# A change to a kernel

A Trainium2 kernel in raw Bass. Each change is traced through the code before it is run; then its result is given, and at the end why.

## The inputs

From the reference program:

~~~python
D_MODEL = 1024
BATCH = 1
SEQ = 512
DEPTH = 1
DEC_BATCH = 8
DEC_SEQ = 1
PAST_LEN = 4096
PAGE_SIZE = 128
N_HEADS = 8
N_KV_HEADS = 2
HEAD_DIM = 64
Q_GROUP = N_HEADS // N_KV_HEADS
WINDOW = 128
ATT_BLOCK = WINDOW
ATT_W = N_HEADS * HEAD_DIM
KV_W = N_KV_HEADS * HEAD_DIM
POOL_WINDOWS = (2, 4, 8, 16)
POOL_GROUPS = 4
POOL_W = D_MODEL // 2
POOL_GC = POOL_W // POOL_GROUPS
POOL_HIST = max(POOL_WINDOWS) - 1
IN_W = ATT_W + 2 * KV_W + POOL_W + 2 * D_MODEL
PEER_HEADS = 8
PEER_NKEYS = 128
PEER_EXPERTS = PEER_NKEYS * PEER_NKEYS
PEER_DQ = 256
PEER_TOPK = 16
PEER_BLOCK = 128
NORM_EPS = 1e-6
kernel_name = 'hybrid_swa_pool_peer_step'
_drawn_inputs = setup_inputs
def setup_inputs(seed: int = 0):
    key = jax.random.key(seed)
    ks = jax.random.split(key, 24)
    def nrm(k, shape, scale=1.0):
        return jax.random.normal(k, shape, jnp.float32) * scale
    win_buf = min(WINDOW, PAST_LEN)
    L = DEPTH
    return {
        'x_prompt': nrm(ks[0], (BATCH, SEQ, D_MODEL)),
        'x_sample': nrm(ks[1], (DEC_BATCH, DEC_SEQ, D_MODEL)),
        'cache_k': nrm(ks[2], (L, DEC_BATCH, win_buf, N_KV_HEADS, HEAD_DIM)),
        'cache_v': nrm(ks[3], (L, DEC_BATCH, win_buf, N_KV_HEADS, HEAD_DIM)),
        'state_pool': nrm(ks[4], (L, DEC_BATCH, POOL_HIST, POOL_W)),
        'c_prompt': nrm(ks[5], (BATCH, D_MODEL)),
        'c_sample': nrm(ks[6], (DEC_BATCH, D_MODEL)),
        'norm1_g': 1.0 + nrm(ks[7], (L, D_MODEL), 0.1),
        'norm2_g': 1.0 + nrm(ks[8], (L, D_MODEL), 0.1),
        'w_ada': nrm(ks[9], (L, D_MODEL, 6 * D_MODEL), 0.5 * D_MODEL ** -0.5),
        'b_ada': nrm(ks[10], (L, 6 * D_MODEL), 0.02),
        'w_in': nrm(ks[11], (L, D_MODEL, IN_W), D_MODEL ** -0.5),
        'q_norm_g': 1.0 + nrm(ks[12], (L, HEAD_DIM), 0.1),
        'k_norm_g': 1.0 + nrm(ks[13], (L, HEAD_DIM), 0.1),
        'attn_sinks': nrm(ks[14], (L, N_HEADS), 0.5),
        'w_pool': nrm(ks[15], (L, POOL_GROUPS, POOL_GC, POOL_GC), POOL_GC ** -0.5),
        'pool_scale': 1.0 + nrm(ks[16], (L, POOL_W), 0.1),
        'w_branch_attn': nrm(ks[17], (L, ATT_W, D_MODEL), ATT_W ** -0.5),
        'w_branch_pool': nrm(ks[18], (L, POOL_W, D_MODEL), POOL_W ** -0.5),
        'w_out': nrm(ks[19], (L, D_MODEL, D_MODEL), D_MODEL ** -0.5),
        'peer_wq': nrm(ks[20], (L, D_MODEL, PEER_HEADS * PEER_DQ), D_MODEL ** -0.5),
        'peer_subkeys': nrm(ks[21], (L, PEER_HEADS, 2, PEER_NKEYS, PEER_DQ // 2), (PEER_DQ // 2) ** -0.5),
        'peer_u': nrm(ks[22], (L, PEER_EXPERTS, D_MODEL), D_MODEL ** -0.5),
        'peer_v': nrm(ks[23], (L, PEER_EXPERTS, D_MODEL), PEER_HEADS ** -0.5),
    }
def setup_inputs(seed=0):
    import zlib
    import numpy as np
    out = dict(_drawn_inputs(seed))
    spreads = {}
    factors = {'norm2_g': 2.747, 'q_norm_g': 8.0, 'attn_sinks': 28.285, 'pool_scale': 3.144}
    for name, (base, spread) in spreads.items():
        noise = np.random.default_rng([zlib.crc32(name.encode()), seed]).standard_normal(out[name].shape)
        drawn = base * np.exp(spread * noise) if base else spread * noise
        out[name] = __import__('jax').numpy.asarray(drawn.astype(out[name].dtype))
    for name, factor in factors.items():
        out[name] = (out[name] * factor).astype(out[name].dtype)
    return out
~~~

## The kernel

This version passes the check below. Parts that the changes do not touch are left out, as marked.

~~~python
import numpy as np
import concourse.bass as bass
from concourse import mybir
F32 = mybir.dt.float32
I32 = mybir.dt.int32
U32 = mybir.dt.uint32
ALU = mybir.AluOpType
ACT = mybir.ActivationFunctionType
X = mybir.AxisListType.X
P = 128
D = 1024
C = D // P
T = 512
NB = T // P
S = 8
TT = T + S
HEADS, KV, HD = 8, 2, 64
G = HEADS // KV
WIN = 128
PG = 4
POOL_WINDOWS = (2, 4, 8, 16)
HIST = 15
PW = PG * P
PH = 8
TOPK = 16
NK = 128
SLOTS = PH * TOPK
EPS = 1e-6
NEG = -1e30
BANKS = 8
CHUNK = 8 * 512
RING = 3
GS = 4
TURN = 4
K_ID = 0
K_BIAS = K_ID + P
K_OWN = K_BIAS + HEADS * 2 * P
K_FIRST = K_OWN + PG * P
K_PREV = K_FIRST + PG * P
K_POOLS = K_PREV + PG * P
K_IOTA = K_POOLS + PG * S
K_BIASS = K_IOTA + TOPK
K_END = K_BIASS + KV * (WIN + 1)
# ... lines 44 to 67 left out
def bank_plan():
    plan = [(("vecT",), "A"), (("cT",), "A")]
# ... lines 70 to 78 left out
    def scores(b):
        return [(("s", b, j), "V") for j in range(G)]
    def values(b):
        halves = (1,) if b == 0 else (0, 1)
        return [k for kv in range(KV) for k in [(("pt", b, kv, h), "A") for h in halves] + [(("o", b, kv), "A")]]
# ... lines 84 to 93 left out
    plan += [(("ada", i), "V") for i in range(6, 12)]
    plan += [(("skT", i), "A") for i in range(4)]
    plan += [(("ss", 2), "V"), (("sss", 2), "V")]
    plan += [(("g2b", i), "A") for i in range(2)] + [(("g2n", i), "A") for i in range(2)]
    for m in range(16):
        if m % 4 == 0:
            plan += [(("pqs", m // 4), "A")]
# ... lines 101 to 118 left out
def decoder_layer(nc, x_prompt, x_sample, cache_k, cache_v, state_pool, c_prompt, c_sample, norm1_g,
# ... lines 120 to 122 left out
    plan = bank_plan()
# ... lines 124 to 131 left out
    def sem(name):
        return nc.alloc_semaphore(name)
# ... lines 134 to 136 left out
    windows_stored, y_stored = sem("windows_stored"), sem("y_stored")
# ... lines 138 to 144 left out
    best_ready, best_exp_ready, routed, gates_ready = sem("best_ready"), sem("best_exp_ready"), sem("routed"), sem("gates_ready")
    u_landed = [sem(f"u_landed_half{i}") for i in range(2)]
    v_landed = [sem(f"v_landed_half{i}") for i in range(2)]
    pad_ready = sem("pad_ready")
    u_used, v_used, idx_copied = sem("u_used"), sem("v_used"), sem("idx_copied")
    gelu_done, coef_ready, diag_ready = sem("gelu_done"), sem("coef_ready"), sem("diag_ready")
    sum_read, x1_rows_ready, y_ready = sem("sum_read"), sem("x1_rows_ready"), sem("y_ready")
    AR = 53200
    arena = nc.alloc_sbuf_tensor("arena", [P, AR], F32)
    top = [0]
    def at(off, n, a=None):
        v = arena[:, off:off + n]
        return v if a is None else v.rearrange("p (a b) -> p a b", a=a)
    def take(n):
        top[0] += n
        assert top[0] <= AR, top[0]
        return top[0] - n
    kc = at(take(K_END), K_END)
    ident = kc[:, K_ID:K_ID + P]
# ... lines 164 to 167 left out
    mods = at(take(48 * 9), 48 * 9, 48)
# ... lines 169 to 172 left out
    xT = at(take(C * TT), C * TT, C)
# ... lines 174 to 206 left out
    sk_rows, skT = at(o_sk, 2048, 16), at(o_sk + 2048, 2048, 16)
    sc = at(take(5 * 16 * NK), 5 * 16 * NK, 80)
    h2n = at(take(5 * D), 5 * D, 5)
    g2b, g2n = at(take(D), D), at(take(D), D)
    o_diag = take(2 * GS * P)
    diags = at(o_diag, 2 * GS * P, 2 * GS)
    pq, pqs = at(o_diag, 1024, 2), at(take(4 * S), 4 * S)
    eidx = at(take(5 * SLOTS), 5 * SLOTS, 5).bitcast(I32)
    best = at(take(5 * SLOTS), 5 * SLOTS, 5)
    r_in, r_cut = at(take(2 * NK), 2 * NK, 2), at(take(2 * NK), 2 * NK, 2)
    r_val = at(take(2 * TOPK), 2 * TOPK, 2)
    r_idx = at(take(2 * TOPK), 2 * TOPK, 2).bitcast(U32)
    r_idxf = at(take(2 * TOPK), 2 * TOPK, 2)
    r_cand, r_cand2 = at(take(TOPK * TOPK), TOPK * TOPK, TOPK), at(take(TOPK * TOPK), TOPK * TOPK)
    r_best = at(take(TOPK), TOPK)
    r_pos = at(take(TOPK), TOPK).bitcast(U32)
    r_half = at(take(2 * TOPK), 2 * TOPK, 2).bitcast(U32)
    r_halff = at(take(2 * TOPK), 2 * TOPK, 2)
    r_hot = at(take(2 * TOPK * TOPK), 2 * TOPK * TOPK, 2 * TOPK)
    r_pick = at(take(2 * TOPK), 2 * TOPK, 2)
    r_e = at(take(TOPK), TOPK)
    r_max, r_sum = at(take(PH), PH), at(take(PH), PH)
    zeros = at(take(P), P)
    y_rows = at(take(D), D)
    acts, gelus, coefs = (at(take(2 * GS), 2 * GS, 2) for _ in range(3))
    pool_pad = at(take(1), 1)
    idx_now = at(take(2 * GS), 2 * GS, 2).bitcast(I32)
    u_rows = [at(o_ring + i * D, D) for i in range(2 * GS)]
    v_rows = [at(o_ring + (2 * GS + i) * D, D) for i in range(2 * GS)]
    assert 4 * GS * D <= RING * CHUNK + 4096
    psum = nc.alloc_psum_tensor("psum", [P, BANKS, 512], F32)
    def bank(key):
        return psum[:, order[key] % BANKS, :]
    def wait_filled(eng, key):
        eng.wait_ge(bank_filled, order[key] + 1)
    def wait_emptied(eng, key):
        eng.wait_ge(emptied_by_act if taker[key] == "A" else emptied_by_dve, turn[key])
    def cols(b):
        return slice(b * P, (b + 1) * P) if b < NB else slice(T, TT)
    def rows(b):
        return P if b < NB else S
    last = plan[-1][0]
    N_SMALL = 11
    STEPS = SLOTS // GS
    AHEAD = 2
# ... lines 252 to 254 left out
    def _(sp):
        for b in range(NB):
            sp.dma_start(xnat[:, b, :], x_prompt[0, b * P:(b + 1) * P, :]).then_inc(x_loaded, 16)
        sp.dma_start(xnat[0:S, NB, :], x_sample[:, 0, :]).then_inc(x_loaded, 16)
        win = w_in[0].rearrange("(k p) n -> p k n", p=P)
        wad = w_ada[0].rearrange("(k p) n -> p k n", p=P)
        wqd = peer_wq[0].rearrange("(k p) n -> p k n", p=P)
        starts = {"q": (0, 512), "kv": (512, 256), "p": (768, 512)}
        for i, (key, _) in enumerate(chunks):
            if i >= RING:
                wait_filled(sp, chunks[i - RING][1])
            r = ring[i % RING]
            wide = r.rearrange("p (k n) -> p k n", k=8)
            if key[0] == "ada":
                src, dst = wad[:, :, key[1] * 512:(key[1] + 1) * 512], wide
            elif key[0] in starts:
                c0, n = starts[key[0]]
                src, dst = win[:, :, c0:c0 + n], wide[:, :, 0:n]
            elif key[0] == "gate":
                c0 = 1280 + key[1] * 512
                src, dst = win[:, :, c0:c0 + 512], wide
            elif key[0] == "wq":
                src, dst = wqd[:, :, key[1] * 512:(key[1] + 1) * 512], wide
            elif key[0] == "wo":
                src, dst = w_out[0].rearrange("(k p) n -> p k n", p=P)[:, :, key[1] * 512:(key[1] + 1) * 512], wide
            elif key[0] == "wb":
                src, dst = w_branch_pool[0].rearrange("(k p) n -> p k n", p=P), r.rearrange("p (k n) -> p k n", k=4)
            else:
                dst = r.rearrange("p (k n) -> p k n", k=4)
                for kv in range(KV):
                    half = w_branch_attn[0, kv * G * HD:(kv + 1) * G * HD, :].rearrange("(j e) n -> e j n", j=G)
                    sp.dma_start(dst[kv * HD:(kv + 1) * HD], half).then_inc(w_loaded[i % RING], 8 * 2)
                continue
            sp.dma_start(dst, src).then_inc(w_loaded[i % RING], 16)
        for b in range(NB + 1):
            sp.wait_ge(y_ready, b + 1)
            dst = y_prompt[0, b * P:(b + 1) * P, :] if b < NB else y_sample[:, 0, :]
            sp.dma_start(dst, y_rows[0:rows(b), :]).then_inc(y_stored, 16)
        sp.wait_ge(y_stored, 16 * (NB + 1))
    def slot_rounds(i):
        n = 0
        for j in range(i % RING, i + 1, RING):
            n += 2 if chunks[j][0] == ("wa",) else 1
        return 16 * n
    @block.gpsimd
    def _(pool):
        pool.dma_start(c9[0:1, :], c_prompt).then_inc(c_loaded, 16)
        pool.dma_start(c9[1:9, :], c_sample).then_inc(c_loaded, 16)
        pool.dma_start(kc, consts).then_inc(consts_loaded, 16)
        pool.dma_start(vec68[0:48, :], b_ada[0].rearrange("(a b) -> a b", b=P)).then_inc(small_loaded, 16)
        pool.dma_start(vec68[48:56, :], norm1_g[0].rearrange("(a b) -> a b", b=P)).then_inc(small_loaded, 16)
        pool.dma_start(vec68[56:64, :], norm2_g[0].rearrange("(a b) -> a b", b=P)).then_inc(small_loaded, 16)
        pool.dma_start(vec68[64:68, :], pool_scale[0].rearrange("(a b) -> a b", b=P)).then_inc(small_loaded, 16)
        pool.dma_start(gqk[:, 0, :], q_norm_g[0:1, :].broadcast_to((P, HD))).then_inc(small_loaded, 16)
        pool.dma_start(gqk[:, 1, :], k_norm_g[0:1, :].broadcast_to((P, HD))).then_inc(small_loaded, 16)
        pool.dma_start(sinks, attn_sinks[0:1, :].broadcast_to((P, HEADS))).then_inc(small_loaded, 16)
        for kv in range(KV):
            pool.dma_start(sinks4[0:G, kv:kv + 1],
                           attn_sinks[0, kv * G:(kv + 1) * G].rearrange("(j o) -> j o", o=1), allow_slow_non_contiguous=True).then_inc(small_loaded, 16)
        pool.dma_start(wpool, w_pool[0].rearrange("g c e -> c g e")).then_inc(small_loaded, 16)
        pool.dma_start(k0[0:S, :], cache_k[0, :, 0].rearrange("b h e -> b (h e)")).then_inc(small_loaded, 16)
        pool.wait_ge(qk_normed, 1)
        pool.dma_start(k_win_p[0, 0].rearrange("t h e -> t (h e)"), zqk[:, NB - 1, 512:640]).then_inc(windows_stored, 16)
        pool.dma_start(v_win_p[0, 0].rearrange("t h e -> t (h e)"), zv[:, NB - 1, :]).then_inc(windows_stored, 16)
        pool.dma_start(pool_p[0, 0], zp[P - HIST:P, NB - 1, :]).then_inc(windows_stored, 16)
        wait_filled(pool, ("d", 1))
        pool.dma_start(pext[0:HIST * S, :], state_pool[0].rearrange("b r c -> r b c")).then_inc(tail_loaded, 16)
        pool.dma_start(pext[HIST * S:P, :], zp[0:S, NB, :]).then_inc(tail_loaded, 16)
        pool.wait_ge(tail_loaded, 32)
        pool.dma_start(pool_s[0].rearrange("b r c -> r b c"), pext[S:P, :]).then_inc(windows_stored, 16)
        wait_filled(pool, ("o", NB - 1, 1))
        for cache, tile, new in ((cache_k, ktile, zqk[0:S, NB, 512:640]), (cache_v, vtile, zv[0:S, NB, :])):
            pool.dma_start(tile[0:WIN - 1], cache[0, :, 1:WIN].rearrange("b s h e -> s b (h e)")).then_inc(cache_loaded, 16)
            pool.dma_start(tile[WIN - 1:WIN], new).then_inc(cache_loaded, 16)
        pool.wait_ge(cache_loaded, 64)
        pool.dma_start(k_win_s[0].rearrange("b s h e -> s b (h e)"), ktile).then_inc(windows_stored, 16)
        pool.dma_start(v_win_s[0].rearrange("b s h e -> s b (h e)"), vtile).then_inc(windows_stored, 16)
        wait_filled(pool, ("ys",))
        pool.dma_start(v0[0:1], cache_v[0:1, :, 0].rearrange("o b h e -> o b (h e)")).then_inc(oldest_v_loaded, 16)
        wait_emptied(pool, ("ABs",))
        pool.dma_start(sk_rows, peer_subkeys[0].rearrange("h c n e -> n (h c) e")).then_inc(subkeys_loaded, 16)
        wait_filled(pool, last)
        pool.memset(pool_pad, 0.0).then_inc(pad_ready, 1)
        pool.wait_ge(pad_ready, 1)
        for b in range(NB + 1):
            R = rows(b)
            pool.wait_ge(routed, b + 1)
            with pool.Fori(0, STEPS // TURN) as it:
                for k in range(TURN):
                    n, half = it * TURN + (b * STEPS + k), k % 2
                    pool.wait_ge(u_used, n + 1)
                    pool.wait_ge(v_used, n + 1)
                    pool.tensor_copy(idx_now[0:R, half, :],
                                     eidx[0:R, b, bass.ds(it * (TURN * GS) + k * GS, GS)]).then_inc(idx_copied, 1)
                    pool.wait_ge(idx_copied, n + 1)
                    pool.tensor_tensor(pool_pad, pool_pad, pool_pad, ALU.mult)
                    for table, buf, landed in ((peer_u, u_rows, u_landed), (peer_v, v_rows, v_landed)):
                        for i in range(GS):
                            pool.indirect_dma_start(
                                out=buf[half * GS + i][0:R, :], out_offset=None, in_=table[0],
                                in_offset=bass.IndirectOffsetOnAxis(ap=idx_now[0:R, half, i:i + 1], axis=0),
                            ).then_inc(landed[half], 16)
        pool.wait_ge(windows_stored, 16 * 6)
    @block.scalar
    def _(act):
        def empty(key, ops):
            wait_filled(act, key)
            for n, (out, in_, f, kw) in enumerate(ops):
                ins = act.activation(out, in_, f, **kw)
            ins.then_inc(emptied_by_act, 1)
        def copy(key, out, in_, f=ACT.Copy, **kw):
            empty(key, [(out, in_, f, kw)])
        act.wait_ge(c_loaded, 32)
# ... lines 368 to 400 left out
        def exps(b):
            lo = P if b == 0 else 0
            act.wait_ge(max_ready, b + 1)
            for h in range(HEADS):
                act.activation(sS[b % 2][:, h, lo:], sS[b % 2][:, h, lo:], ACT.Exp, bias=nmax[:, h:h + 1],
                               accum_out=ssum[:, h:h + 1])
            act.activation(ssink, ssink, ACT.Exp).then_inc(exps_ready, 1)
# ... lines 408 to 416 left out
        def pooled(b):
            copy(("d", b), dT[:, :, cols(b)], bank(("d", b)).rearrange("p (a b) -> p a b", a=PG))
# ... lines 419 to 439 left out
        src = bank(("pts",))
        empty(("pts",), [(pTs[:, 0:64], src[:, 0:64], ACT.Copy, {}), (pTs[0:1, 64:128], src[0:1, 64:128], ACT.Copy, {})])
        copy(("os",), attT[:, :, T:TT], bank(("os",))[:, 0:32].rearrange("p (b j) -> p j b", j=G))
        act.wait_ge(x1_ready, 1)
        act.activation(squares, xT, ACT.Square).then_inc(squares_ready, 1)
        for i in range(4):
            copy(("skT", i), skT[:, 4 * i:4 * i + 4, :], bank(("skT", i)).rearrange("p (a b) -> p a b", a=4))
        wait_emptied(act, ("sss", 2))
        act.activation(root, msq, ACT.Sqrt).then_inc(root_ready, 1)
        for i in range(2):
            copy(("g2b", i), g2b[:, i * 512:(i + 1) * 512], bank(("g2b", i)))
        for i in range(2):
            copy(("g2n", i), g2n[0:S, i * 512:(i + 1) * 512], bank(("g2n", i))[0:S])
        for m in range(16):
            if m % 4 == 0:
                if m:
# ... lines 456 to 460 left out
        for b in range(NB + 1):
            for i in range(2):
                copy(("h2n", b, i), h2n[0:rows(b), b, i * 512:(i + 1) * 512], bank(("h2n", b, i))[0:rows(b)])
        def gate_exp(b):
            act.wait_ge(best_ready, b + 1)
            act.activation(best[0:rows(b), b, :], best[0:rows(b), b, :], ACT.Exp).then_inc(best_exp_ready, 1)
        gate_exp(0)
        for b in range(NB + 1):
            R = rows(b)
            with act.Fori(0, STEPS // TURN) as it:
                for k in range(TURN):
                    n, half = it * TURN + (b * STEPS + k), k % 2
                    act.wait_ge(u_used, n + 1 + AHEAD)
                    act.activation(gelus[0:R, half, :], acts[0:R, half, :], ACT.Gelu_apprx_tanh).then_inc(gelu_done, 1)
                    act.wait_ge(coef_ready, n + 1)
                    act.wait_ge(v_used, n + 1)
                    for i in range(GS):
                        ins = act.activation(diags[0:R, half * GS + i, 0:R], ident[0:R, 0:R], ACT.Copy,
                                             scale=coefs[0:R, half, i:i + 1])
                    ins.then_inc(diag_ready, 1)
            if b < NB:
                gate_exp(b + 1)
    @block.vector
    def _(dve):
        steps = [0, None]
        def link(ins):
            if steps[1] is not None:
                dve.drain()
                return
            ins.then_inc(dve_step, 1)
            steps[0] += 1
            dve.wait_ge(dve_step, steps[0])
# ... lines 493 to 495 left out
        def mean_squares(n):
            wait_filled(dve, ("ss", n))
            dve.tensor_scalar(msq[:, 0:T], bank(("ss", n)), 1.0 / D, EPS, ALU.mult, ALU.add).then_inc(emptied_by_dve, 1)
            wait_filled(dve, ("sss", n))
            dve.tensor_scalar(msq[:, T:TT], bank(("sss", n))[:, 0:S], 1.0 / D, EPS, ALU.mult, ALU.add).then_inc(emptied_by_dve, 1)
        def ada(i):
            wait_filled(dve, ("ada", i))
            bias = vecT[:, 4 * i:4 * i + 4].unsqueeze(2).broadcast_to((P, 4, 9))
            dve.tensor_tensor(mods[:, 4 * i:4 * i + 4, :], bank(("ada", i))[:, 0:36].rearrange("p (a b) -> p a b", a=4),
                              bias, ALU.add).then_inc(emptied_by_dve, 1)
# ... lines 506 to 541 left out
        def scores(b):
            lo = P if b == 0 else 0
            if b >= 2:
                wait_filled(dve, ("pt", b - 2, 1, 1))
            for j in range(G):
                wait_filled(dve, ("s", b, j))
                dve.scalar_tensor_tensor(sS[b % 2][:, 2 * j:2 * j + 2, lo:], bank(("s", b, j)).rearrange("p (v s) -> p v s", v=KV)[:, :, lo:],
                                         HD ** -0.5, bias[:, 2 * j:2 * j + 2, lo:], ALU.mult, ALU.add).then_inc(emptied_by_dve, 1)
        def maxima(b):
            lo = P if b == 0 else 0
            wait_emptied(dve, ("s", b, G - 1))
            link(dve.tensor_reduce(nmax, sS[b % 2][:, :, lo:], X, ALU.max))
            link(dve.tensor_tensor(nmax, nmax, sinks, ALU.max))
            link(dve.tensor_scalar(nmax, nmax, -1.0, None, ALU.mult))
            dve.tensor_tensor(ssink, sinks, nmax, ALU.add).then_inc(max_ready, 1)
        def probabilities(b):
            lo = P if b == 0 else 0
            dve.wait_ge(exps_ready, b + 1)
            link(dve.tensor_tensor(srec, ssum, ssink, ALU.add))
            link(dve.reciprocal(srec, srec))
            s = sS[b % 2][:, :, lo:]
            dve.tensor_tensor(s, s, srec.unsqueeze(2).broadcast_to((P, HEADS, 2 * P - lo)), ALU.mult).then_inc(probs_ready, 1)
# ... lines 564 to 601 left out
            dve.tensor_tensor(mT[:, n, 0:T], bank(("A", n)), ga[:, n, 0:T], ALU.mult).then_inc(emptied_by_dve, 1)
# ... lines 603 to 625 left out
        scv = sc.rearrange("p (b m) n -> p b m n", b=5)
        for m in range(16):
            if m % 4 == 0:
                wait_filled(dve, ("scs", m // 4))
                dve.tensor_copy(scv[0:S, NB, m:m + 4, :], bank(("scs", m // 4))[0:S].rearrange("p (a b) -> p a b", a=4)).then_inc(emptied_by_dve, 1)
            if m:
                wait_filled(dve, ("sc", m - 1))
                dve.tensor_copy(scv[:, 0:NB, m - 1, :], bank(("sc", m - 1)).rearrange("p (a b) -> p a b", a=NB)).then_inc(emptied_by_dve, 1)
        wait_filled(dve, ("sc", 15))
        dve.tensor_copy(scv[:, 0:NB, 15, :], bank(("sc", 15)).rearrange("p (a b) -> p a b", a=NB)).then_inc(emptied_by_dve, 1)
        wait_emptied(dve, ("sc", 15))
        link(dve.memset(zeros, 0.0))
        dve.memset(u_rows[0][:, 0:1], 0.0).then_inc(u_used, AHEAD)
        dve.wait_ge(u_used, AHEAD)
        iota = kc[:, K_IOTA:K_IOTA + TOPK]
        def top16(R, values, index, src, cut):
            link(dve.max(values[:, 0:8], src))
            link(dve.max_index(index[:, 0:8], values[:, 0:8], src))
            link(dve.match_replace(cut, values[:, 0:8], src, -3e38))
            link(dve.max(values[:, 8:16], cut))
            link(dve.max_index(index[:, 8:16], values[:, 8:16], cut))
        def route(b, h):
            R = rows(b)
            link(dve.tensor_copy(r_in[0:R], scv[0:R, b, bass.ds(h * 2, 2), :]))
            for c in range(2):
                top16(R, r_val[0:R, c, :], r_idx[0:R, c, :], r_in[0:R, c, :], r_cut[0:R, c, :])
            link(dve.tensor_copy(r_idxf[0:R], r_idx[0:R]))
            link(dve.tensor_tensor(r_cand[0:R], r_val[0:R, 0, :].unsqueeze(2).broadcast_to((R, TOPK, TOPK)),
                                   r_val[0:R, 1, :].unsqueeze(1).broadcast_to((R, TOPK, TOPK)), ALU.add))
            flat = r_cand[0:R].rearrange("p a b -> p (a b)")
            top16(R, r_best[0:R], r_pos[0:R], flat, r_cand2[0:R])
            link(dve.tensor_copy(best[0:R, b, bass.ds(h * TOPK, TOPK)], r_best[0:R]))
            link(dve.tensor_scalar(r_half[0:R, 0, :], r_pos[0:R], 4, None, ALU.logical_shift_right))
            link(dve.tensor_scalar(r_half[0:R, 1, :], r_pos[0:R], 15, None, ALU.bitwise_and))
            link(dve.tensor_copy(r_halff[0:R], r_half[0:R]))
            hot = r_hot[0:R].rearrange("p (c k) i -> p c k i", c=2)
            link(dve.tensor_tensor(r_hot[0:R], r_halff[0:R].rearrange("p c k -> p (c k)").unsqueeze(2).broadcast_to((R, 2 * TOPK, TOPK)),
                                   iota[0:R].unsqueeze(1).broadcast_to((R, 2 * TOPK, TOPK)), ALU.is_equal))
            link(dve.tensor_tensor(hot, hot, r_idxf[0:R].unsqueeze(2).broadcast_to((R, 2, TOPK, TOPK)), ALU.mult))
            link(dve.tensor_reduce(r_pick[0:R].rearrange("p c k -> p (c k)"), r_hot[0:R], X, ALU.add))
            link(dve.scalar_tensor_tensor(r_e[0:R], r_pick[0:R, 0, :], float(NK), r_pick[0:R, 1, :], ALU.mult, ALU.add))
            link(dve.tensor_copy(eidx[0:R, b, bass.ds(h * TOPK, TOPK)], r_e[0:R]))
        def softmax_begin(b):
            R = rows(b)
            v = best[0:R, b, :].rearrange("p (h k) -> p h k", h=PH)
            link(dve.tensor_copy(r_max[0:R].unsqueeze(2), v[:, :, 0:1]))
            dve.tensor_tensor(v, v, r_max[0:R].unsqueeze(2).broadcast_to((R, PH, TOPK)), ALU.subtract).then_inc(best_ready, 1)
            dve.nop().then_inc(routed, 1)
        def softmax_end(b):
            R = rows(b)
            v = best[0:R, b, :].rearrange("p (h k) -> p h k", h=PH)
            dve.wait_ge(best_exp_ready, b + 1)
            link(dve.tensor_reduce(r_sum[0:R], v, X, ALU.add))
            link(dve.reciprocal(r_sum[0:R], r_sum[0:R]))
            link(dve.tensor_tensor(v, v, r_sum[0:R].unsqueeze(2).broadcast_to((R, PH, TOPK)), ALU.mult))
        def loop(count, body):
            with dve.Fori(0, count) as it:
                steps[1] = it
                body(it)
            steps[1] = None
        loop(PH, lambda it: route(0, it))
        softmax_begin(0)
        softmax_end(0)
        for b in range(NB + 1):
            R = rows(b)
            def one_turn(it):
                for k in range(TURN):
                    n, half = it * TURN + (b * STEPS + k), k % 2
                    dve.wait_ge(u_landed[half], it * (TURN // 2 * GS * 16) + (b * STEPS // 2 + k // 2 + 1) * GS * 16)
                    for i in range(GS):
                        rows_i = u_rows[half * GS + i][0:R, :]
                        ins = dve.tensor_tensor_reduce(rows_i, rows_i, h2n[0:R, b, :], 1.0, 0.0,
                                                       ALU.mult, ALU.add, acts[0:R, half, i:i + 1])
                    ins.then_inc(u_used, 1)
                    if k == 0 and b < NB:
                        route(b + 1, it)
                    dve.wait_ge(gelu_done, n + 1)
                    dve.tensor_tensor(coefs[0:R, half, :], gelus[0:R, half, :],
                                      best[0:R, b, bass.ds(it * (TURN * GS) + k * GS, GS)], ALU.mult).then_inc(coef_ready, 1)
            loop(STEPS // TURN, one_turn)
            if b < NB:
                softmax_begin(b + 1)
                softmax_end(b + 1)
            dve.wait_ge(v_used, AHEAD + (b + 1) * STEPS)
            if b:
                dve.wait_ge(y_stored, 16 * b)
            g2 = g2b if b < NB else g2n
            for i in range(2):
                h = slice(i * 512, (i + 1) * 512)
                ins = dve.tensor_tensor(y_rows[0:R, h], psum[0:R, 2 * (b % 2) + i, :], g2[0:R, h], ALU.mult)
            ins.then_inc(sum_read, 1)
            dve.wait_ge(sum_read, b + 1)
            dve.wait_ge(x1_rows_ready, b + 1)
            for i in range(2):
                h = slice(i * 512, (i + 1) * 512)
                ins = dve.tensor_tensor(y_rows[0:R, h], y_rows[0:R, h], psum[0:R, 4 + i, :], ALU.add)
            ins.then_inc(y_ready, 1)
    @block.tensor
    def _(pe):
        def begin(key):
            i = order[key]
            if i >= BANKS:
                wait_emptied(pe, plan[i - BANKS][0])
            return bank(key)
        def end(ins):
            ins.then_inc(bank_filled, 1)
        def chunk(key):
            i = chunk_at[key]
            pe.wait_ge(w_loaded[i % RING], slot_rounds(i))
            k = 4 if key[0] in ("wa", "wb") else 8
            return ring[i % RING].rearrange("p (k n) -> p k n", k=k)
        def product(out, pairs):
            for n, (a, b) in enumerate(pairs):
                ins = pe.matmul(out, a, b, start=(n == 0), stop=(n == len(pairs) - 1))
            return ins
        def mean_squares(n):
            pe.wait_ge(squares_ready, n)
            end(product(begin(("ss", n)), [(ones, squares[:, c, 0:T]) for c in range(C)]))
            end(product(begin(("sss", n))[:, 0:S], [(ones, squares[:, c, T:TT]) for c in range(C)]))
        def ada(i):
            w = chunk(("ada", i))
            o = begin(("ada", i))
            for n in range(4):
                ins = product(o[:, n * 9:(n + 1) * 9], [(w[:, k, n * P:(n + 1) * P], scT[:, k, :]) for k in range(8)])
            end(ins)
# ... lines 751 to 933 left out
            for c in range(4):
                ins = pe.matmul(o[:, c * P:(c + 1) * P], mods[:, 40 + 4 * i + c, 0:1].broadcast_to((P, P)), ident, start=True, stop=True)
            end(ins)
        for i in range(2):
            o = begin(("g2n", i))
            for c in range(4):
                ins = pe.transpose(o[0:S, c * P:(c + 1) * P], mods[:, 40 + 4 * i + c, 1:9], ident)
            end(ins)
        pe.wait_ge(h_ready, 2)
        def subkey_scores(m):
            o = begin(("sc", m))
            wait_emptied(pe, ("pq", m))
            for b in range(NB):
                ins = pe.matmul(o[:, b * P:(b + 1) * P], pq[:, m % 2, b * P:(b + 1) * P], skT[:, m, :], start=True, stop=True)
            end(ins)
# ... lines 949 to 972 left out
        for key, _ in plan[-BANKS:]:
            wait_emptied(pe, key)
        pe.nop().then_inc(v_used, AHEAD)
        for b in range(NB + 1):
            R = rows(b)
            pe.wait_ge(u_used, AHEAD)
            if b >= 2:
                pe.wait_ge(sum_read, b - 1)
            for i in range(2):
                pe.matmul(psum[0:R, 2 * (b % 2) + i, :], zeros[:, 0:R], zeros[:, 0:1].broadcast_to((P, 512)),
                          start=True, stop=False, skip_group_check=True)
            if b:
                pe.wait_ge(y_ready, b)
            for i in range(2):
                for c in range(4):
                    ins = pe.transpose(psum[0:R, 4 + i, c * P:(c + 1) * P], xT[:, 4 * i + c, cols(b)], ident)
            ins.then_inc(x1_rows_ready, 1)
            with pe.Fori(0, STEPS // TURN) as it:
                for k in range(TURN):
                    n, half = it * TURN + (b * STEPS + k), k % 2
                    pe.wait_ge(v_landed[half], it * (TURN // 2 * GS * 16) + (b * STEPS // 2 + k // 2 + 1) * GS * 16)
                    pe.wait_ge(diag_ready, n + 1)
                    if R < P:
                        pe.matmul(psum[:, 6, 0:1], zeros, zeros[:, 0:1], start=True, stop=True)
                    for i in range(GS):
                        for h in range(2):
                            ins = pe.matmul(psum[0:R, 2 * (b % 2) + h, :], diags[0:R, half * GS + i, 0:R],
                                            v_rows[half * GS + i][0:R, h * 512:(h + 1) * 512],
                                            start=False, stop=False, skip_group_check=True)
                    ins.then_inc(v_used, 1)
    block.__exit__(None, None, None)
_INS = ['x_prompt', 'x_sample', 'cache_k', 'cache_v', 'state_pool', 'c_prompt', 'c_sample', 'norm1_g', 'norm2_g', 'w_ada',
        'b_ada', 'w_in', 'q_norm_g', 'k_norm_g', 'attn_sinks', 'w_pool', 'pool_scale', 'w_branch_attn', 'w_branch_pool',
        'w_out', 'peer_wq', 'peer_subkeys', 'peer_u', 'peer_v']
_OUTS = [(1, T, D), (S, 1, D), (1, 1, WIN, KV, HD), (1, 1, WIN, KV, HD), (1, 1, HIST, PW),
         (1, S, WIN, KV, HD), (1, S, WIN, KV, HD), (1, S, HIST, PW)]
def kernel(**inputs):
# ... lines 1010 to 1013 left out
    for name in _INS:
        a = np.ascontiguousarray(inputs[name])
        arrays[f"in_{name}"] = a
        args.append(nc.dram_tensor(f"in_{name}", a.shape, mybir.dt.from_np(a.dtype), kind="ExternalInput").ap())
    arrays["in_consts"] = constants()
    args.append(nc.dram_tensor("in_consts", arrays["in_consts"].shape, F32, kind="ExternalInput").ap())
    for i, shape in enumerate(_OUTS):
        args.append(nc.dram_tensor(f"out_{i}", shape, F32, kind="ExternalOutput").ap())
# ... lines 1022 to 1025 left out
~~~

## The check

Each version is built for the chip and then run in the instruction-level simulator with its race detector on. The run must end, and the outputs must be finite and agree with the reference within bounds. A version can fail by a data race, a semaphore race, a deadlock, NaN or inf, wrong values, a read of memory that it has not written, or a refusal by the build. The simulator fills memory that was never written with NaN and refuses most reads of bytes that still belong to an earlier tile.

## Change 1, to the kernel above

~~~diff
--- before.py
+++ after.py
@@ -94,7 +94,7 @@
     plan += [(("ada", i), "V") for i in range(6, 12)]
     plan += [(("skT", i), "A") for i in range(4)]
     plan += [(("ss", 2), "V"), (("sss", 2), "V")]
-    plan += [(("g2b", i), "A") for i in range(2)] + [(("g2n", i), "A") for i in range(2)]
+    plan += [(("g2b", i), "A") for i in range(2)]
     for m in range(16):
         if m % 4 == 0:
             plan += [(("pqs", m // 4), "A")]
@@ -145,6 +145,9 @@
     best_ready, best_exp_ready, routed, gates_ready = sem("best_ready"), sem("best_exp_ready"), sem("routed"), sem("gates_ready")
     u_landed = [sem(f"u_landed_half{i}") for i in range(2)]
     v_landed = [sem(f"v_landed_half{i}") for i in range(2)]
+    sample_routed, sample_u_landed, sample_v_landed = sem("sample_routed"), sem("sample_u_landed"), sem("sample_v_landed")
+    sample_turned, sample_summed, sample_coef_ready, sample_out_ready = sem("sample_turned"), sem("sample_summed"), sem("sample_coef_ready"), sem("sample_out_ready")
+    sample_h_ready, sample_h_used = sem("sample_h_ready"), sem("sample_h_used")
     pad_ready = sem("pad_ready")
     u_used, v_used, idx_copied = sem("u_used"), sem("v_used"), sem("idx_copied")
     gelu_done, coef_ready, diag_ready = sem("gelu_done"), sem("coef_ready"), sem("diag_ready")
@@ -207,7 +210,7 @@
     sk_rows, skT = at(o_sk, 2048, 16), at(o_sk + 2048, 2048, 16)
     sc = at(take(5 * 16 * NK), 5 * 16 * NK, 80)
     h2n = at(take(5 * D), 5 * D, 5)
-    g2b, g2n = at(take(D), D), at(take(D), D)
+    g2b = at(take(D), D)
     o_diag = take(2 * GS * P)
     diags = at(o_diag, 2 * GS * P, 2 * GS)
     pq, pqs = at(o_diag, 1024, 2), at(take(4 * S), 4 * S)
@@ -229,7 +232,9 @@
     zeros = at(take(P), P)
     y_rows = at(take(D), D)
     acts, gelus, coefs = (at(take(2 * GS), 2 * GS, 2) for _ in range(3))
-    pool_pad = at(take(1), 1)
+    idx_s, gate_s, act_s, out_s = at(take(S), S).bitcast(I32), at(take(S), S), at(take(S), S), at(take(C * S), C * S, C)
+    eidx_f = at(take(SLOTS), SLOTS)
+    pool_pad = at(take(3), 3)
     idx_now = at(take(2 * GS), 2 * GS, 2).bitcast(I32)
     u_rows = [at(o_ring + i * D, D) for i in range(2 * GS)]
     v_rows = [at(o_ring + (2 * GS + i) * D, D) for i in range(2 * GS)]
@@ -336,24 +341,34 @@
         wait_filled(pool, last)
         pool.memset(pool_pad, 0.0).then_inc(pad_ready, 1)
         pool.wait_ge(pad_ready, 1)
-        for b in range(NB + 1):
-            R = rows(b)
+        for b in range(NB):
             pool.wait_ge(routed, b + 1)
             with pool.Fori(0, STEPS // TURN) as it:
                 for k in range(TURN):
                     n, half = it * TURN + (b * STEPS + k), k % 2
                     pool.wait_ge(u_used, n + 1)
-                    pool.wait_ge(v_used, n + 1)
-                    pool.tensor_copy(idx_now[0:R, half, :],
-                                     eidx[0:R, b, bass.ds(it * (TURN * GS) + k * GS, GS)]).then_inc(idx_copied, 1)
+                    pool.tensor_copy(idx_now[:, half, :],
+                                     eidx[:, b, bass.ds(it * (TURN * GS) + k * GS, GS)]).then_inc(idx_copied, 1)
                     pool.wait_ge(idx_copied, n + 1)
-                    pool.tensor_tensor(pool_pad, pool_pad, pool_pad, ALU.mult)
                     for table, buf, landed in ((peer_u, u_rows, u_landed), (peer_v, v_rows, v_landed)):
+                        if table is peer_v:
+                            pool.wait_ge(v_used, n + 1)
+                        c = 2 if table is peer_v else 1
+                        pool.tensor_tensor(pool_pad[:, c:c + 1], pool_pad[:, 0:1], pool_pad[:, 0:1], ALU.mult)
                         for i in range(GS):
                             pool.indirect_dma_start(
-                                out=buf[half * GS + i][0:R, :], out_offset=None, in_=table[0],
-                                in_offset=bass.IndirectOffsetOnAxis(ap=idx_now[0:R, half, i:i + 1], axis=0),
+                                out=buf[half * GS + i], out_offset=None, in_=table[0],
+                                in_offset=bass.IndirectOffsetOnAxis(ap=idx_now[:, half, i:i + 1], axis=0),
                             ).then_inc(landed[half], 16)
+        pool.wait_ge(sample_routed, 1)
+        pool.wait_ge(u_used, AHEAD + NB * STEPS)
+        for s in range(S):
+            pool.indirect_dma_start(out=u_rows[s], out_offset=None, in_=peer_u[0],
+                                    in_offset=bass.IndirectOffsetOnAxis(ap=idx_s[:, s:s + 1], axis=0)).then_inc(sample_u_landed, 16)
+        pool.wait_ge(v_used, AHEAD + NB * STEPS)
+        for s in range(S):
+            pool.indirect_dma_start(out=v_rows[s], out_offset=None, in_=peer_v[0],
+                                    in_offset=bass.IndirectOffsetOnAxis(ap=idx_s[:, s:s + 1], axis=0)).then_inc(sample_v_landed, 16)
         pool.wait_ge(windows_stored, 16 * 6)
     @block.scalar
     def _(act):
@@ -448,8 +463,6 @@
         act.activation(root, msq, ACT.Sqrt).then_inc(root_ready, 1)
         for i in range(2):
             copy(("g2b", i), g2b[:, i * 512:(i + 1) * 512], bank(("g2b", i)))
-        for i in range(2):
-            copy(("g2n", i), g2n[0:S, i * 512:(i + 1) * 512], bank(("g2n", i))[0:S])
         for m in range(16):
             if m % 4 == 0:
                 if m:
@@ -465,7 +478,7 @@
             act.wait_ge(best_ready, b + 1)
             act.activation(best[0:rows(b), b, :], best[0:rows(b), b, :], ACT.Exp).then_inc(best_exp_ready, 1)
         gate_exp(0)
-        for b in range(NB + 1):
+        for b in range(NB):
             R = rows(b)
             with act.Fori(0, STEPS // TURN) as it:
                 for k in range(TURN):
@@ -478,8 +491,9 @@
                         ins = act.activation(diags[0:R, half * GS + i, 0:R], ident[0:R, 0:R], ACT.Copy,
                                              scale=coefs[0:R, half, i:i + 1])
                     ins.then_inc(diag_ready, 1)
-            if b < NB:
-                gate_exp(b + 1)
+            gate_exp(b + 1)
+        act.wait_ge(sample_summed, 1)
+        act.activation(act_s, act_s, ACT.Gelu_apprx_tanh).then_inc(gelu_done, 1)
     @block.vector
     def _(dve):
         steps = [0, None]
@@ -638,33 +652,59 @@
         dve.memset(u_rows[0][:, 0:1], 0.0).then_inc(u_used, AHEAD)
         dve.wait_ge(u_used, AHEAD)
         iota = kc[:, K_IOTA:K_IOTA + TOPK]
-        def top16(R, values, index, src, cut):
-            link(dve.max(values[:, 0:8], src))
-            link(dve.max_index(index[:, 0:8], values[:, 0:8], src))
-            link(dve.match_replace(cut, values[:, 0:8], src, -3e38))
-            link(dve.max(values[:, 8:16], cut))
-            link(dve.max_index(index[:, 8:16], values[:, 8:16], cut))
-        def route(b, h):
+        def first8(values, index, src, cut):
+            for v, s in zip(values, src):
+                dve.max(v[:, 0:8], s)
+            dve.drain()
+            for v, i, s, c in zip(values, index, src, cut):
+                dve.max_index(i[:, 0:8], v[:, 0:8], s)
+                dve.match_replace(c, v[:, 0:8], s, -3e38)
+            dve.drain()
+        def next8(values, index, cut):
+            for v, c in zip(values, cut):
+                dve.max(v[:, 8:16], c)
+            dve.drain()
+            for v, i, c in zip(values, index, cut):
+                dve.max_index(i[:, 8:16], v[:, 8:16], c)
+            dve.drain()
+        def route(b, h, part):
             R = rows(b)
-            link(dve.tensor_copy(r_in[0:R], scv[0:R, b, bass.ds(h * 2, 2), :]))
-            for c in range(2):
-                top16(R, r_val[0:R, c, :], r_idx[0:R, c, :], r_in[0:R, c, :], r_cut[0:R, c, :])
-            link(dve.tensor_copy(r_idxf[0:R], r_idx[0:R]))
-            link(dve.tensor_tensor(r_cand[0:R], r_val[0:R, 0, :].unsqueeze(2).broadcast_to((R, TOPK, TOPK)),
-                                   r_val[0:R, 1, :].unsqueeze(1).broadcast_to((R, TOPK, TOPK)), ALU.add))
+            halves = range(2)
+            vals, idxs = [r_val[0:R, c, :] for c in halves], [r_idx[0:R, c, :] for c in halves]
+            cuts = [r_cut[0:R, c, :] for c in halves]
             flat = r_cand[0:R].rearrange("p a b -> p (a b)")
-            top16(R, r_best[0:R], r_pos[0:R], flat, r_cand2[0:R])
-            link(dve.tensor_copy(best[0:R, b, bass.ds(h * TOPK, TOPK)], r_best[0:R]))
-            link(dve.tensor_scalar(r_half[0:R, 0, :], r_pos[0:R], 4, None, ALU.logical_shift_right))
-            link(dve.tensor_scalar(r_half[0:R, 1, :], r_pos[0:R], 15, None, ALU.bitwise_and))
-            link(dve.tensor_copy(r_halff[0:R], r_half[0:R]))
-            hot = r_hot[0:R].rearrange("p (c k) i -> p c k i", c=2)
-            link(dve.tensor_tensor(r_hot[0:R], r_halff[0:R].rearrange("p c k -> p (c k)").unsqueeze(2).broadcast_to((R, 2 * TOPK, TOPK)),
-                                   iota[0:R].unsqueeze(1).broadcast_to((R, 2 * TOPK, TOPK)), ALU.is_equal))
-            link(dve.tensor_tensor(hot, hot, r_idxf[0:R].unsqueeze(2).broadcast_to((R, 2, TOPK, TOPK)), ALU.mult))
-            link(dve.tensor_reduce(r_pick[0:R].rearrange("p c k -> p (c k)"), r_hot[0:R], X, ALU.add))
-            link(dve.scalar_tensor_tensor(r_e[0:R], r_pick[0:R, 0, :], float(NK), r_pick[0:R, 1, :], ALU.mult, ALU.add))
-            link(dve.tensor_copy(eidx[0:R, b, bass.ds(h * TOPK, TOPK)], r_e[0:R]))
+            if part == 0:
+                dve.tensor_copy(r_in[0:R], scv[0:R, b, bass.ds(h * 2, 2), :])
+                dve.drain()
+                first8(vals, idxs, [r_in[0:R, c, :] for c in halves], cuts)
+            if part == 1:
+                next8(vals, idxs, cuts)
+                dve.tensor_copy(r_idxf[0:R], r_idx[0:R])
+                dve.tensor_tensor(r_cand[0:R], r_val[0:R, 0, :].unsqueeze(2).broadcast_to((R, TOPK, TOPK)),
+                                  r_val[0:R, 1, :].unsqueeze(1).broadcast_to((R, TOPK, TOPK)), ALU.add)
+                dve.drain()
+            if part == 2:
+                first8([r_best[0:R]], [r_pos[0:R]], [flat], [r_cand2[0:R]])
+                next8([r_best[0:R]], [r_pos[0:R]], [r_cand2[0:R]])
+            if part == 3:
+                dve.tensor_copy(best[0:R, b, bass.ds(h * TOPK, TOPK)], r_best[0:R])
+                dve.tensor_scalar(r_half[0:R, 0, :], r_pos[0:R], 4, None, ALU.logical_shift_right)
+                dve.tensor_scalar(r_half[0:R, 1, :], r_pos[0:R], 15, None, ALU.bitwise_and)
+                dve.drain()
+                dve.tensor_copy(r_halff[0:R], r_half[0:R])
+                dve.drain()
+                hot = r_hot[0:R].rearrange("p (c k) i -> p c k i", c=2)
+                dve.tensor_tensor(r_hot[0:R], r_halff[0:R].rearrange("p c k -> p (c k)").unsqueeze(2).broadcast_to((R, 2 * TOPK, TOPK)),
+                                  iota[0:R].unsqueeze(1).broadcast_to((R, 2 * TOPK, TOPK)), ALU.is_equal)
+                dve.drain()
+                dve.tensor_tensor(hot, hot, r_idxf[0:R].unsqueeze(2).broadcast_to((R, 2, TOPK, TOPK)), ALU.mult)
+                dve.drain()
+                dve.tensor_reduce(r_pick[0:R].rearrange("p c k -> p (c k)"), r_hot[0:R], X, ALU.add)
+                dve.drain()
+                dve.scalar_tensor_tensor(r_e[0:R], r_pick[0:R, 0, :], float(NK), r_pick[0:R, 1, :], ALU.mult, ALU.add)
+                dve.drain()
+                dve.tensor_copy(eidx[0:R, b, bass.ds(h * TOPK, TOPK)], r_e[0:R])
+                dve.drain()
         def softmax_begin(b):
             R = rows(b)
             v = best[0:R, b, :].rearrange("p (h k) -> p h k", h=PH)
@@ -683,43 +723,60 @@
                 steps[1] = it
                 body(it)
             steps[1] = None
-        loop(PH, lambda it: route(0, it))
+        loop(PH, lambda it: [route(0, it, part) for part in range(4)])
         softmax_begin(0)
         softmax_end(0)
-        for b in range(NB + 1):
+        for b in range(NB):
             R = rows(b)
             def one_turn(it):
                 for k in range(TURN):
                     n, half = it * TURN + (b * STEPS + k), k % 2
                     dve.wait_ge(u_landed[half], it * (TURN // 2 * GS * 16) + (b * STEPS // 2 + k // 2 + 1) * GS * 16)
                     for i in range(GS):
-                        rows_i = u_rows[half * GS + i][0:R, :]
-                        ins = dve.tensor_tensor_reduce(rows_i, rows_i, h2n[0:R, b, :], 1.0, 0.0,
-                                                       ALU.mult, ALU.add, acts[0:R, half, i:i + 1])
+                        rows_i = u_rows[half * GS + i]
+                        ins = dve.tensor_tensor_reduce(rows_i, rows_i, h2n[:, b, :], 1.0, 0.0,
+                                                       ALU.mult, ALU.add, acts[:, half, i:i + 1])
                     ins.then_inc(u_used, 1)
-                    if k == 0 and b < NB:
-                        route(b + 1, it)
+                    route(b + 1, it, k)
                     dve.wait_ge(gelu_done, n + 1)
-                    dve.tensor_tensor(coefs[0:R, half, :], gelus[0:R, half, :],
-                                      best[0:R, b, bass.ds(it * (TURN * GS) + k * GS, GS)], ALU.mult).then_inc(coef_ready, 1)
+                    dve.tensor_tensor(coefs[:, half, :], gelus[:, half, :],
+                                      best[:, b, bass.ds(it * (TURN * GS) + k * GS, GS)], ALU.mult).then_inc(coef_ready, 1)
             loop(STEPS // TURN, one_turn)
-            if b < NB:
-                softmax_begin(b + 1)
-                softmax_end(b + 1)
+            softmax_begin(b + 1)
+            softmax_end(b + 1)
             dve.wait_ge(v_used, AHEAD + (b + 1) * STEPS)
             if b:
                 dve.wait_ge(y_stored, 16 * b)
-            g2 = g2b if b < NB else g2n
             for i in range(2):
                 h = slice(i * 512, (i + 1) * 512)
-                ins = dve.tensor_tensor(y_rows[0:R, h], psum[0:R, 2 * (b % 2) + i, :], g2[0:R, h], ALU.mult)
+                ins = dve.tensor_tensor(y_rows[:, h], psum[:, 2 * (b % 2) + i, :], g2b[:, h], ALU.mult)
             ins.then_inc(sum_read, 1)
             dve.wait_ge(sum_read, b + 1)
             dve.wait_ge(x1_rows_ready, b + 1)
             for i in range(2):
                 h = slice(i * 512, (i + 1) * 512)
-                ins = dve.tensor_tensor(y_rows[0:R, h], y_rows[0:R, h], psum[0:R, 4 + i, :], ALU.add)
+                ins = dve.tensor_tensor(y_rows[:, h], y_rows[:, h], psum[:, 4 + i, :], ALU.add)
             ins.then_inc(y_ready, 1)
+        dve.tensor_copy(eidx_f[0:S, :], eidx[0:S, NB, :]).then_inc(sample_turned, 1)
+        dve.wait_ge(sample_turned, 2)
+        dve.tensor_copy(idx_s, psum[:, 6, 0:S]).then_inc(sample_routed, 1)
+        dve.tensor_copy(gate_s, psum[:, 6, S:2 * S])
+        dve.wait_ge(sample_u_landed, 16 * S)
+        for s in range(S):
+            dve.wait_ge(sample_h_ready, s + 1)
+            dve.tensor_tensor_reduce(u_rows[s].rearrange("p (a b) -> p a b", a=2), u_rows[s].rearrange("p (a b) -> p a b", a=2),
+                                     psum[:, 2 * (s % 2):2 * (s % 2) + 2, :], 1.0, 0.0,
+                                     ALU.mult, ALU.add, act_s[:, s:s + 1]).then_inc(sample_h_used, 1)
+        dve.wait_ge(sample_h_used, S)
+        dve.nop().then_inc(sample_summed, 1)
+        dve.wait_ge(gelu_done, NB * STEPS + 1)
+        dve.tensor_tensor(act_s, act_s, gate_s, ALU.mult).then_inc(sample_coef_ready, 1)
+        dve.wait_ge(sample_out_ready, 1)
+        link(dve.tensor_tensor(out_s, psum[:, 7, 0:C * S].rearrange("p (a b) -> p a b", a=C), mods[:, 40:48, 1:9], ALU.mult))
+        dve.tensor_tensor(out_s, out_s, xT[:, :, T:TT], ALU.add).then_inc(sample_coef_ready, 1)
+        dve.wait_ge(sample_out_ready, 2)
+        dve.wait_ge(y_stored, 16 * NB)
+        dve.tensor_copy(y_rows[0:S, :].rearrange("p (a b) -> p a b", a=2), psum[0:S, 4:6, :]).then_inc(y_ready, 1)
     @block.tensor
     def _(pe):
         def begin(key):
@@ -934,11 +991,6 @@
             for c in range(4):
                 ins = pe.matmul(o[:, c * P:(c + 1) * P], mods[:, 40 + 4 * i + c, 0:1].broadcast_to((P, P)), ident, start=True, stop=True)
             end(ins)
-        for i in range(2):
-            o = begin(("g2n", i))
-            for c in range(4):
-                ins = pe.transpose(o[0:S, c * P:(c + 1) * P], mods[:, 40 + 4 * i + c, 1:9], ident)
-            end(ins)
         pe.wait_ge(h_ready, 2)
         def subkey_scores(m):
             o = begin(("sc", m))
@@ -973,33 +1025,53 @@
         for key, _ in plan[-BANKS:]:
             wait_emptied(pe, key)
         pe.nop().then_inc(v_used, AHEAD)
-        for b in range(NB + 1):
-            R = rows(b)
+        for b in range(NB):
             pe.wait_ge(u_used, AHEAD)
             if b >= 2:
                 pe.wait_ge(sum_read, b - 1)
             for i in range(2):
-                pe.matmul(psum[0:R, 2 * (b % 2) + i, :], zeros[:, 0:R], zeros[:, 0:1].broadcast_to((P, 512)),
+                pe.matmul(psum[:, 2 * (b % 2) + i, :], zeros, zeros[:, 0:1].broadcast_to((P, 512)),
                           start=True, stop=False, skip_group_check=True)
             if b:
                 pe.wait_ge(y_ready, b)
             for i in range(2):
                 for c in range(4):
-                    ins = pe.transpose(psum[0:R, 4 + i, c * P:(c + 1) * P], xT[:, 4 * i + c, cols(b)], ident)
+                    ins = pe.transpose(psum[:, 4 + i, c * P:(c + 1) * P], xT[:, 4 * i + c, cols(b)], ident)
             ins.then_inc(x1_rows_ready, 1)
             with pe.Fori(0, STEPS // TURN) as it:
                 for k in range(TURN):
                     n, half = it * TURN + (b * STEPS + k), k % 2
                     pe.wait_ge(v_landed[half], it * (TURN // 2 * GS * 16) + (b * STEPS // 2 + k // 2 + 1) * GS * 16)
                     pe.wait_ge(diag_ready, n + 1)
-                    if R < P:
-                        pe.matmul(psum[:, 6, 0:1], zeros, zeros[:, 0:1], start=True, stop=True)
                     for i in range(GS):
                         for h in range(2):
-                            ins = pe.matmul(psum[0:R, 2 * (b % 2) + h, :], diags[0:R, half * GS + i, 0:R],
-                                            v_rows[half * GS + i][0:R, h * 512:(h + 1) * 512],
+                            ins = pe.matmul(psum[:, 2 * (b % 2) + h, :], diags[:, half * GS + i, :],
+                                            v_rows[half * GS + i][:, h * 512:(h + 1) * 512],
                                             start=False, stop=False, skip_group_check=True)
                     ins.then_inc(v_used, 1)
+        pe.wait_ge(sample_turned, 1)
+        pe.transpose(psum[:, 6, 0:S], eidx_f[0:S, :], ident[0:S, 0:S])
+        pe.transpose(psum[:, 6, S:2 * S], best[0:S, NB, :], ident[0:S, 0:S]).then_inc(sample_turned, 1)
+        pe.wait_ge(sum_read, NB)
+        for s in range(S):
+            if s >= 2:
+                pe.wait_ge(sample_h_used, s - 1)
+            for h in range(2):
+                ins = pe.matmul(psum[:, 2 * (s % 2) + h, :], ident[0:S, s:s + 1].broadcast_to((S, P)),
+                                h2n[0:S, NB, h * 512:(h + 1) * 512], start=True, stop=True)
+            ins.then_inc(sample_h_ready, 1)
+        pe.wait_ge(sample_v_landed, 16 * S)
+        pe.wait_ge(sample_coef_ready, 1)
+        for s in range(S):
+            for c in range(C):
+                ins = pe.matmul(psum[:, 7, c * S + s:c * S + s + 1], v_rows[s][:, c * P:(c + 1) * P], act_s[:, s:s + 1],
+                                start=True, stop=True)
+        ins.then_inc(sample_out_ready, 1)
+        pe.wait_ge(sample_coef_ready, 2)
+        pe.wait_ge(y_ready, NB)
+        for c in range(C):
+            ins = pe.transpose(psum[0:S, 4 + c // 4, c % 4 * P:(c % 4 + 1) * P], out_s[:, c, :], ident)
+        ins.then_inc(sample_out_ready, 1)
     block.__exit__(None, None, None)
 _INS = ['x_prompt', 'x_sample', 'cache_k', 'cache_v', 'state_pool', 'c_prompt', 'c_sample', 'norm1_g', 'norm2_g', 'w_ada',
         'b_ada', 'w_in', 'q_norm_g', 'k_norm_g', 'attn_sinks', 'w_pool', 'pool_scale', 'w_branch_attn', 'w_branch_pool',
~~~

### Trace

1. The diff, in order.
 - `bank_plan` loses `("g2n", 0..1)`, so later keys shift by two banks.
 - New `sample_*` semaphores are added. `g2n` (1024 floats) is removed. `idx_s, gate_s, act_s` (8 each), `out_s` (64) and `eidx_f` (128) are added, and `pool_pad` becomes 3 wide.
 - Pool: blocks 0..3 only, `v_used` waited only before the V gathers, then 16 gathers for the samples.
 - ACT: no g2n copy, four blocks, and one extra Gelu on `act_s`.
 - DVE: routing is split in four parts with drains, and a sample tail is added.
 - PE: no g2n transposes, four blocks, and a sample tail on banks 6, 0-3, 7 and 4-5.

2. Space. 1024 floats go and 8+8+8+64+128+2 = 218 come, so the arena shrinks.

3. Plan shift. Do any fixed bank numbers rely on the old rotation? `bank(key)` uses `order[key] % BANKS`, and PE's `begin` waits on `plan[i - BANKS]`. The fixed banks are used only after PE waits for every key in `plan[-BANKS:]`, which covers all eight residues. The g2n fill, its copy and its plan entries all vanish together. Part of `bank_plan` is left out; the printed part stays consistent.

4. Early U gathers. Formerly all gathers waited `v_used >= n + 1`, so `h2n` was complete before any TTR. At n=0 a U gather now needs `wait_filled(pool, last)`, `routed >= 1` and `u_used >= 1`. The last fill ends PE's reads of the ring, so overwriting it is ordered after them. Can the DVE read `h2n[:, 0, :]` before ACT writes it? The DVE first runs `softmax_end(0)`, which waits `best_exp_ready >= 1`. ACT increments that in `gate_exp(0)`, after all h2n copies, and the Trainium skill (PSUM page) calls the ScalarE queue strict FIFO. The order survives by this other route.

5. `idx_now` reuse. At step n=2, half 0 is rewritten after only `u_used >= 3`, meaning U step 0 is consumed. V gathers of step 0 may not have landed. Can the copy overwrite indices they still read? Between them Pool issued the step-1 copy and waited `idx_copied >= 2`. The Trainium skill's GPSIMD page says an instruction completes only when all eight cores are done, and that software descriptors are generated on a pair of those cores. A generating core reaches the step-1 copy after finishing step 0's descriptors, so the indices are consumed. The same holds at n=64 and n=127. What remains is a detector that charges the index read to the transfer itself; that reading would be a race.

6. `pool_pad`. Columns 1 and 2 are written and column 0 is only read, after `pad_ready`. Rewrites of one column are a step apart, with the `idx_copied` wait between. The row buffers also hold: V at n waits `v_used >= n + 1`, which is 2 + (n-1) completed PE steps, ending with n-2. Semaphore `v_landed[half]` therefore has one step in flight.

7. Routing parts. Part 0 copies `r_in`, drains, takes both maxima, drains, then runs `max_index` and `match_replace`, which both read and write different tiles; drain. Part 1 reads `r_cut`, drains before `max_index`, drains, then makes `r_idxf` and `r_cand`, which share no tile; drain. Part 2 drains after each pair. Part 3: `r_half` both rows, drain, `r_halff`, drain, `r_hot`, drain, multiply, drain, reduce, drain, `r_e`, drain, `eidx`, drain. TURN = 4, so k = 0..3 covers every part, and `it` 0..7 covers the eight heads. The TTR and coefficient writes between the parts touch `u_rows`, `acts`, `coefs` and `best[:, b]`; routing writes `best[:, b+1]`.

8. Counts. STEPS = 32, NB = 4. `u_used` and `v_used` end at 2+128 = 130, which the sample gathers wait for. `routed` reaches 5 and Pool needs 4. `gate_exp(4)` waits `best_ready >= 5`, given by `softmax_begin(4)` at b=3. `sum_read` ends at 4 and `y_ready` at 4 before the tail.

9. Sample turn. `eidx_f[0:8, :]` copies drained integers below 16384, exact in fp32; `sample_turned` = 1. PE transposes [8,128] with an 8x8 identity into bank 6 columns 0:8, then `best[0:8, NB, :]` into 8:16, giving 2. A second start clears bits, not data. DVE copies `idx_s` as int32 and raises `sample_routed`. All 128 partitions of `idx_s` are written, matching 128 slots.

10. Sample dot products. PE waits `sum_read >= 4`, so banks 0-3 are free. For s=0 it fills banks 0-1 with row 0 of h2n, s=1 banks 2-3, and s=2 waits `sample_h_used >= 1`; s=7 waits 6, which is TTR 5 on the same banks. Each matmul writes 512 columns, one bank. The TTR takes one PSUM input spanning two banks and one SBUF input; a multi-bank read is allowed. The output and both inputs are [128,2,512]. All eight `u_rows` are landed at count 128, the only wait value used.

11. Gelu exchange. `sample_h_used >= 8` precedes the nop, so the nop's early increment is harmless. ACT then writes `act_s` in place, moving `gelu_done` from 128 to 129, exactly the DVE's wait. `gate_s` was written before the eight awaited TTRs, so it is settled when multiplied.

12. Sample output. PE waits all V rows and `sample_coef_ready >= 1`. Each matmul has K=128 slots, M=128 and N=1, into bank 7 column c*8+s, covering 0..63 once. DVE views it as [P,8,8], multiplies by `mods[:, 40:48, 1:9]` (the columns the removed g2n used), links, and adds `xT[:, :, T:TT]`, the residual the old code transposed. The second increment gives 2, and it needs PE's earlier `sample_out_ready`, so neither wait can be met by the wrong one.

13. Last store. PE waits `y_ready >= 4`, so banks 4-5 are read out. Eight transposes fill [8,1024] across them; the DVE waits `sample_out_ready >= 2` and `y_stored >= 64`, then copies two banks and lifts `y_ready` to 5, SP's final wait on `y_ready`. No cycle appears: DVE needs PE's turn before `sample_routed`, and PE issues that turn before waiting for V rows.

14. Weighing. No certain fault is found. The riskiest new access is the rewrite of `idx_now[:, half, :]` before `v_used` is waited; `pool.wait_ge(idx_copied, n + 1)` of the preceding step closes it on the engine. Next is the early U path, closed by `dve.wait_ge(best_exp_ready, b + 1)`. The forecast is a pass, with a reported data race on the indices as the main alternative.

Verdict before the run: it passes the check (chance of passing: 77 in 100).

### Result

The version failed with a data race.

~~~text
RaceCondition: Single-core race (core 0)
WRITE(arena) without proper synchronization with prior op READ(arena) that updates v_landed_half0 to 16, but this WRITE only waited on v_landed_half0 >= 0.
Prior Instruction I-198 :  PL DMACopy out=[dt.float32@arena_set+21472:[[53200, 128], [1, 1024]]] in=[dt.float32@in_peer_v_set:[[1024, 16384], [1, 1024]], dt.int32@arena_set+51571:[[53200, 128], [1, 1]], R[Pool_last_index_196]] queue=qPoolDynamic mode=Copy oob_is_err=True cce_op=AluOpType.bypass single_packet=False ant_dge_precooked=False  update:S[v_landed_half0]+=16
Current Instruction I-249 :  PL TensorCopy out=[dt.int32@arena_set+51571:[[53200, 128], [1, 4]]] in=[dt.int32@arena_set:R[Pool_tmp_254][[53200, 128], [1, 4]]]  update:S[idx_copied]++1
~~~

## Trying a fix

Step 5 names it: I-249, the `idx_now` half-0 copy at offset 51571, rewrites the word that I-198, the first half-0 `peer_v` gather, reads. No wait reaches `v_landed_half0` 16; completing Pool's step-1 copy does not order that read. V needs its own indices, rewritten after `v_used`.

~~~diff
--- before.py
+++ after.py
@@ -151,4 +151,5 @@
     pad_ready = sem("pad_ready")
     u_used, v_used, idx_copied = sem("u_used"), sem("v_used"), sem("idx_copied")
+    idx_v_copied = sem("idx_v_copied")
     gelu_done, coef_ready, diag_ready = sem("gelu_done"), sem("coef_ready"), sem("diag_ready")
     sum_read, x1_rows_ready, y_ready = sem("sum_read"), sem("x1_rows_ready"), sem("y_ready")
@@ -237,4 +238,5 @@
     pool_pad = at(take(3), 3)
     idx_now = at(take(2 * GS), 2 * GS, 2).bitcast(I32)
+    idx_v = at(take(2 * GS), 2 * GS, 2).bitcast(I32)
     u_rows = [at(o_ring + i * D, D) for i in range(2 * GS)]
     v_rows = [at(o_ring + (2 * GS + i) * D, D) for i in range(2 * GS)]
@@ -354,10 +356,13 @@
                         if table is peer_v:
                             pool.wait_ge(v_used, n + 1)
+                            pool.tensor_copy(idx_v[:, half, :], idx_now[:, half, :]).then_inc(idx_v_copied, 1)
+                            pool.wait_ge(idx_v_copied, n + 1)
                         c = 2 if table is peer_v else 1
+                        idx = idx_v if table is peer_v else idx_now
                         pool.tensor_tensor(pool_pad[:, c:c + 1], pool_pad[:, 0:1], pool_pad[:, 0:1], ALU.mult)
                         for i in range(GS):
                             pool.indirect_dma_start(
                                 out=buf[half * GS + i], out_offset=None, in_=table[0],
-                                in_offset=bass.IndirectOffsetOnAxis(ap=idx_now[:, half, i:i + 1], axis=0),
+                                in_offset=bass.IndirectOffsetOnAxis(ap=idx[:, half, i:i + 1], axis=0),
                             ).then_inc(landed[half], 16)
         pool.wait_ge(sample_routed, 1)
~~~

Only U gathers now read `idx_now`; at step n, `u_used >= n + 1` proves that the DVE waited for step n-2. The `idx_v` copy follows `v_used >= n + 1`, so PE waited for the same step's V gathers. U still starts before that wait. `idx_v_copied` rises once per step, and eight floats fit the arena. The remaining risk is a fault in the new sample tail, which the first race kept from being reached. Chance of passing: 80 in 100.

The patched version passed the check.

The pass confirms that this race is gone and that the new sample tail holds in the simulator; the patched version was not run on a chip. The patch cures the fault by real order and keeps the early U gathers, giving up eight floats and one more Pool copy and wait per step. "Only U gathers now read `idx_now`" is false: the new `idx_v` copy reads it too. "V needs its own indices" names one remedy; waiting for `v_used` before the index copy would also order it, but would hold the U gathers back again.

## Why change 1 failed

The rule comes from the message: the index operand belongs to the DMA until its completion is proved, for instance by awaiting its completion semaphore, directly or through a semaphore that another engine raises after awaiting it. Before the change, `pool.wait_ge(v_used, n + 1)` stood in front of the copy and gave that order through PE.

Chip harm is unclear. If the Q7 cores read indices while generating descriptors, the step-1 `idx_copied >= 2` wait likely protects them.

The trace in hindsight. Step 5 found the exact pair, n=2 over step 0's V gathers, and then closed it with "so the indices are consumed". That assumed, without a printed line for it, that an indirect DMA is finished with `idx_now` once its descriptors are generated. It even named the charge the checker makes, and step 14 still ranked a pass first.

The printed diff showed the missing order. With the wait in its old place, n=2 needs `v_used >= 3`, so PE step 0 was done, after PE's wait for `v_landed[0]` at 64. The change moves this wait behind the copy, while `idx_now` keeps two halves. `idx_copied` is raised by copies alone and at n=2 carries nothing about the completion of step 0's V gathers.

The other counts recount correctly: 218 floats, 130 for `u_used` and `v_used`, `y_ready` 5. The patched version keeps the sample tail unchanged.

To carry over. When a wait is moved behind the rewrite of an indirect DMA's index tile, check that some earlier wait still implies the completion of every gather reading that slot, V as well as U. A semaphore raised by the index copies does not show it to this checker.
